# A change to a kernel

A Trainium2 kernel in Tile for eight cores. Each change is traced through the code before it is run; then its result is given, and at the end why.

## The reference

~~~python
import math
import jax, jax.numpy as jnp
from jax import lax
import numpy as np
D_MODEL = 1024
BATCH = 1
SEQ = 1024
DEPTH = 1
PLE_DIM = 256
N_DIFF_HEADS = 8
DIFF_HEAD_DIM = 64
DIFF_V_DIM = 2 * DIFF_HEAD_DIM
N_RET_HEADS = 4
RET_KEY_DIM = 128
RET_VAL_DIM = 2 * RET_KEY_DIM
D_FF = 4 * D_MODEL
Q_BLOCK = 128
RET_CHUNK = 128
EPS = 1e-6
DIFF_QK_W = N_DIFF_HEADS * 2 * DIFF_HEAD_DIM
DIFF_V_W = N_DIFF_HEADS * DIFF_V_DIM
RET_QK_W = N_RET_HEADS * RET_KEY_DIM
RET_V_W = N_RET_HEADS * RET_VAL_DIM
IN_SPLITS = (DIFF_QK_W, DIFF_QK_W, DIFF_V_W,
             RET_QK_W, RET_QK_W, RET_V_W, RET_V_W,
             D_MODEL, D_MODEL)
D_IN = sum(IN_SPLITS)
kernel_name = "hybrid_diffattn_retention_gated_block"
def rms_norm(x, g):
    xf = x.astype(jnp.float32)
    y = xf * lax.rsqrt(jnp.mean(xf * xf, axis=-1, keepdims=True) + EPS)
    return (y * g.astype(jnp.float32)).astype(x.dtype)
def alibi_slopes(n_heads):
    return 2.0 ** (-8.0 * jnp.arange(1, n_heads + 1, dtype=jnp.float32) / n_heads)
def diff_attention(q, k, v, lam):
    B, S, H, _, d = q.shape
    e = v.shape[-1]
    n_blocks = S // Q_BLOCK
    scale = d ** -0.5
    kpos = jnp.arange(S)
    slopes = alibi_slopes(H)[:, None, None, None]
    def block(i):
        start = i * Q_BLOCK
        qb = lax.dynamic_slice_in_dim(q, start, Q_BLOCK, axis=1)
        s = jnp.einsum('bqhcd,bkhcd->bhcqk', qb, k).astype(jnp.float32) * scale
        qpos = start + jnp.arange(Q_BLOCK)
        dist = (qpos[:, None] - kpos[None, :]).astype(jnp.float32)
        logits = jnp.where(dist >= 0, s - slopes * dist, -jnp.inf)
        probs = jax.nn.softmax(logits, axis=-1)
        a = probs[:, :, 0] - lam * probs[:, :, 1]
        return jnp.einsum('bhqk,bkhe->bqhe', a.astype(v.dtype), v)
    out = lax.map(block, jnp.arange(n_blocks))
    return out.transpose(1, 0, 2, 3, 4).reshape(B, S, H, e)
def retention(q, k, v):
    B, S, H, dk = q.shape
    dv = v.shape[-1]
    C = RET_CHUNK
    n_chunks = S // C
    dt = q.dtype
    log_gamma = jnp.log(1.0 - 2.0 ** (-5.0 - jnp.arange(H, dtype=jnp.float32)))
    pos = jnp.arange(C, dtype=jnp.float32)
    rel = pos[:, None] - pos[None, :]
    decay_intra = jnp.where(rel >= 0, jnp.exp(log_gamma[:, None, None] * rel), 0.0).astype(dt)
    q_decay = jnp.exp(log_gamma[None, :] * (pos[:, None] + 1.0)).astype(dt)
    k_decay = jnp.exp(log_gamma[:, None] * (C - 1.0 - pos[None, :])).astype(dt)
    chunk_decay = jnp.exp(log_gamma * C).astype(dt)
    k = k * (dk ** -0.5)
    to_chunks = lambda t: t.reshape(B, n_chunks, C, H, t.shape[-1]).transpose(1, 0, 2, 3, 4)
    qc, kc, vc = to_chunks(q), to_chunks(k), to_chunks(v)
    def step(R, inp):
        qi, ki, vi = inp
        s = jnp.einsum('bnhk,bmhk->bhnm', qi, ki) * decay_intra
        intra = jnp.einsum('bhnm,bmhv->bnhv', s, vi)
        cross = jnp.einsum('bnhk,bhkv->bnhv', qi, R) * q_decay[None, :, :, None]
        R_new = R * chunk_decay[None, :, None, None] + jnp.einsum('bmhk,bmhv,hm->bhkv', ki, vi, k_decay)
        return R_new, intra + cross
    R0 = jnp.zeros((B, H, dk, dv), dt)
    _, out = lax.scan(step, R0, (qc, kc, vc))
    return out.transpose(1, 0, 2, 3, 4).reshape(B, S, H, dv)
def setup_float32(seed: int = 0) -> dict:
    key = jax.random.key(0)
    ks = jax.random.split(key, 24)
    f32 = jnp.float32
    nrm = lambda k, shape, s: (jax.random.normal(k, shape, f32) * s)
    gain = lambda k, shape: 1.0 + 0.02 * jax.random.normal(k, shape, f32)
    L = DEPTH
    return {
        "x": nrm(ks[0], (BATCH, SEQ, D_MODEL), 1.0),
        "p": nrm(ks[1], (DEPTH, BATCH, SEQ, PLE_DIM), 1.0),
        "g_mix": gain(ks[2], (L, D_MODEL)),
        "w_in": nrm(ks[3], (L, D_MODEL, D_IN), D_MODEL ** -0.5),
        "lam_q1": nrm(ks[4], (L, DIFF_HEAD_DIM), 0.1),
        "lam_k1": nrm(ks[5], (L, DIFF_HEAD_DIM), 0.1),
        "lam_q2": nrm(ks[6], (L, DIFF_HEAD_DIM), 0.1),
        "lam_k2": nrm(ks[7], (L, DIFF_HEAD_DIM), 0.1),
        "g_diff_sub": gain(ks[8], (L, DIFF_V_DIM)),
        "g_ret_sub": gain(ks[9], (L, N_RET_HEADS, RET_VAL_DIM)),
        "w_branch_diff": nrm(ks[10], (L, DIFF_V_W, D_MODEL), DIFF_V_W ** -0.5),
        "w_branch_ret": nrm(ks[11], (L, RET_V_W, D_MODEL), RET_V_W ** -0.5),
        "w_out": nrm(ks[12], (L, D_MODEL, D_MODEL), D_MODEL ** -0.5),
        "g_mlp": gain(ks[13], (L, D_MODEL)),
        "w_ff1": nrm(ks[14], (L, D_MODEL, D_FF), D_MODEL ** -0.5),
        "w_ff2": nrm(ks[15], (L, D_FF, D_MODEL), D_FF ** -0.5),
        "g_ple": gain(ks[16], (L, D_MODEL)),
        "w_ple_gate": nrm(ks[17], (L, D_MODEL, D_MODEL), D_MODEL ** -0.5),
        "w_ple": nrm(ks[18], (L, PLE_DIM, D_MODEL), PLE_DIM ** -0.5),
        "g_final": gain(ks[19], (D_MODEL,)),
    }
def reference_float32(x, p, g_mix, w_in, lam_q1, lam_k1, lam_q2, lam_k2, g_diff_sub, g_ret_sub,
              w_branch_diff, w_branch_ret, w_out, g_mlp, w_ff1, w_ff2, g_ple, w_ple_gate,
              w_ple, g_final):
    B, S, _ = x.shape
    split_idx = list(np.cumsum(IN_SPLITS)[:-1])
    for i in range(DEPTH):
        h = rms_norm(x, g_mix[i])
        proj = h @ w_in[i]
        qa, ka, va, qr, kr, vr, gr, gate_a, gate_r = jnp.split(proj, split_idx, axis=-1)
        lam_init = 0.8 - 0.6 * math.exp(-0.3 * i)
        lam = (jnp.exp(jnp.sum(lam_q1[i] * lam_k1[i]).astype(jnp.float32))
               - jnp.exp(jnp.sum(lam_q2[i] * lam_k2[i]).astype(jnp.float32)) + lam_init)
        qa = qa.reshape(B, S, N_DIFF_HEADS, 2, DIFF_HEAD_DIM)
        ka = ka.reshape(B, S, N_DIFF_HEADS, 2, DIFF_HEAD_DIM)
        va = va.reshape(B, S, N_DIFF_HEADS, DIFF_V_DIM)
        ya = diff_attention(qa, ka, va, lam)
        ya = (rms_norm(ya, g_diff_sub[i]) * (1.0 - lam_init)).reshape(B, S, DIFF_V_W)
        qr = qr.reshape(B, S, N_RET_HEADS, RET_KEY_DIM)
        kr = kr.reshape(B, S, N_RET_HEADS, RET_KEY_DIM)
        vr = vr.reshape(B, S, N_RET_HEADS, RET_VAL_DIM)
        yr = rms_norm(retention(qr, kr, vr), g_ret_sub[i]).reshape(B, S, RET_V_W)
        yr = jax.nn.silu(gr) * yr
        mixed = (jax.nn.sigmoid(gate_a) * (ya @ w_branch_diff[i])
                 + jax.nn.sigmoid(gate_r) * (yr @ w_branch_ret[i]))
        x = x + mixed @ w_out[i]
        h2 = rms_norm(x, g_mlp[i])
        x = x + jnp.square(jax.nn.relu(h2 @ w_ff1[i])) @ w_ff2[i]
        gate_p = jax.nn.sigmoid(rms_norm(x, g_ple[i]) @ w_ple_gate[i])
        x = x + gate_p * (p[i] @ w_ple[i])
    return rms_norm(x, g_final)
_drawn_inputs = setup_float32
def setup_float32(seed=0):
    import zlib
    import numpy as np
    out = dict(_drawn_inputs(seed))
    spreads = {}
    factors = {'g_mix': 2.93,
     'lam_k1': 4.391,
     'lam_q2': 4.605,
     'g_diff_sub': 178.721,
     'g_ret_sub': 75.953,
     'g_mlp': 10.022,
     'g_ple': 200.0,
     'g_final': 22.994,
     'p': 8.0,
     'w_ple_gate': 8.0,
     'w_ple': 8.0}
    for name, (base, spread) in spreads.items():
        noise = np.random.default_rng([zlib.crc32(name.encode()), seed]).standard_normal(out[name].shape)
        drawn = base * np.exp(spread * noise) if base else spread * noise
        out[name] = __import__('jax').numpy.asarray(drawn.astype(out[name].dtype))
    for name, factor in factors.items():
        out[name] = (out[name] * factor).astype(out[name].dtype)
    return out
def setup_inputs():
    return {k: jnp.asarray(v).astype(jnp.bfloat16) for k, v in setup_float32(0).items()}
def reference(**inputs):
    out = reference_float32(**{k: v.astype(jnp.float32) for k, v in inputs.items()})
    return jax.tree.map(lambda v: v.astype(jnp.bfloat16), out)
~~~

## The kernel

This version passes the check below.

~~~python
import numpy as np
from contextlib import ExitStack
import concourse.bass as bass
import concourse.tile as tile
from concourse import mybir
F32 = mybir.dt.float32
F16 = mybir.dt.float16
BF16 = mybir.dt.bfloat16
ACT = mybir.ActivationFunctionType
ALU = mybir.AluOpType
GROUPS = [list(range(8))]
EPS = 1e-6
P = 128
NT = 8
def input_shard_spec():
    return {}
def _tables():
    f = np.float64
    ident = np.eye(P, dtype=np.float16)
    q = np.arange(P)[:, None].astype(f)
    u = np.arange(1024)[None, :].astype(f)
    bias = np.zeros((8, P, 1024), np.float16)
    for h in range(8):
        slope = 2.0 ** (-(h + 1))
        dist = q + 896 - u
        bias[h] = np.where(dist >= 0, -slope * dist, -60000.0).astype(np.float16)
    m = np.arange(P).astype(f)
    dm = np.zeros((8, P, P), np.float16)
    cst = np.zeros((8, P, 2), np.float32)
    qd = np.zeros((8, P, P), np.float32)
    for c in range(8):
        g = np.log(1.0 - 2.0 ** (-5.0 - (c // 2)))
        dm[c] = np.where(m[None, :] >= m[:, None], np.exp(-g * (m[:, None] + 1)), 0.0)
        cst[c, :, 0] = np.exp(g * (P - 1 - m))
        cst[c, :, 1] = np.exp(g * P)
        qd[c] = np.exp(g * (m + 1))[None, :]
    return ident, bias, dm, cst, qd
def kernel(tc, ins, outs):
    nc = tc.nc
    out = outs[0]
    ident_np, bias_np, dm_np, cst_np, qd_np = _tables()
    ident_d = nc.inline_tensor(ident_np, name="ident_tab")
    bias_d = nc.inline_tensor(bias_np, name="bias_tab")
    dm_d = nc.inline_tensor(dm_np, name="dm_tab")
    cst_d = nc.inline_tensor(cst_np, name="cst_tab")
    qd_d = nc.inline_tensor(qd_np, name="qd_tab")
    pid = nc.sync.partition_id()
    w_in = ins["w_in"]
    with ExitStack() as st:
        const = st.enter_context(tc.sbuf_pool(name="const", bufs=1))
        ring = st.enter_context(tc.sbuf_pool(name="ring", bufs=13))
        small = st.enter_context(tc.sbuf_pool(name="small", bufs=4))
        attn_stack = ExitStack()
        attn = attn_stack.enter_context(tc.sbuf_pool(name="attn", bufs=1))
        ps_stack = ExitStack()
        sps = ps_stack.enter_context(tc.psum_pool(name="sps", bufs=2))
        mm = ps_stack.enter_context(tc.psum_pool(name="mm", bufs=2))
        at = ps_stack.enter_context(tc.psum_pool(name="at", bufs=1))
        def slot(shape, dt=BF16):
            return ring.tile(shape, dt, name="w", tag="w")
        def load_cols(src):
            r = []
            for j in range(src.shape[1] // 512):
                t = slot([P, NT, 512])
                nc.sync.dma_start(out=t[:], in_=src[:, j * 512:(j + 1) * 512].rearrange("(k p) c -> p k c", p=P))
                r.append(t)
            return r
        def w_sec(dst, off):
            nc.sync.dma_start(
                out=dst, in_=w_in[0, :, bass.ds(off, P)].rearrange("(k p) c -> p k c", p=P)
            )
        head = pid // 2
        ident = const.tile([P, P], F16, name="ident")
        xs = [slot([P, 4, 1024]) for _ in range(2)]
        def load_x(t):
            nc.sync.dma_start(out=xs[t // 4][:, t % 4, :], in_=ins["x"][0, t * P:(t + 1) * P, :])
        load_x(0)
        load_x(1)
        grow = const.tile([40, P], BF16, name="grow")
        nc.sync.dma_start(out=ident[:], in_=ident_d[:, :])
        for j, n in enumerate(("g_mix", "g_mlp", "g_ple", "g_final", "g_ret_sub")):
            src = ins[n][:] if n == "g_final" else ins[n].rearrange("l h v -> (l h v)") if n == "g_ret_sub" else ins[n][0, :]
            nc.sync.dma_start(out=grow[j * 8:(j + 1) * 8, :], in_=src.rearrange("(k p) -> k p", p=P))
        load_x(2)
        load_x(3)
        wq = slot([P, NT, 384])
        w_sec(wq[:, :, 0:128], pid * 128)
        w_sec(wq[:, :, 128:256], pid * 128 + 1024)
        for t in range(4, 8):
            load_x(t)
        w_sec(wq[:, :, 256:384], pid * 128 + 2048)
        biasT = attn.tile([P, 1024], F16, name="biasT")
        nc.sync.dma_start(out=biasT[:], in_=bias_d[bass.ds(pid, 1), :, :].rearrange("o p f -> p (o f)"))
        lamt = const.tile([P, 4, 64], BF16, name="lamt")
        for j, n in enumerate(("lam_q1", "lam_k1", "lam_q2", "lam_k2")):
            nc.sync.dma_start(out=lamt[:, j, :], in_=ins[n][0, :].partition_broadcast(P))
        wr = slot([P, NT, 256])
        w_sec(wr[:, :, 0:128], head * 128 + 3072)
        w_sec(wr[:, :, 128:256], head * 128 + 3584)
        wv = slot([P, NT, 256])
        w_sec(wv[:, :, 0:128], pid * 128 + 4096)
        w_sec(wv[:, :, 128:256], pid * 128 + 5120)
        dmT = attn.tile([P, P], F16, name="dmT")
        nc.sync.dma_start(out=dmT[:], in_=dm_d[bass.ds(pid, 1), :, :].rearrange("o p f -> p (o f)"))
        qd = attn.tile([P, P], F32, name="qd")
        nc.sync.dma_start(out=qd[:], in_=qd_d[bass.ds(pid, 1), :, :].rearrange("o p f -> p (o f)"))
        cst = const.tile([P, 2], F32, name="cst")
        nc.sync.dma_start(out=cst[:], in_=cst_d[bass.ds(pid, 1), :, :].rearrange("o p f -> p (o f)"))
        kdec, cdec = cst[:, 0:1], cst[:, 1:2]
        gcol = const.tile([P, 1], BF16, name="gcol")
        nc.sync.dma_start(out=gcol[:], in_=ins["g_diff_sub"][0, :].rearrange("(p o) -> p o", o=1))
        hT = [ring.tile([P, NT, 512], F16, name="hT", tag="hT", bufs=2) for _ in range(2)]
        misc = slot([P, 4, 1024])
        xown, pown = misc[:, 2, :], misc[:, 3, 0:256]
        nc.sync.dma_start(out=xown, in_=ins["x"][0, bass.ds(pid * 128, 128), :])
        nc.sync.dma_start(out=pown, in_=ins["p"][0, 0, bass.ds(pid * 128, 128), :])
        wga = load_cols(w_in[0, :, 6144:7168])
        wgr = load_cols(w_in[0, :, 7168:8192])
        wpl = misc[:, 0:2, :]
        nc.sync.dma_start(out=wpl, in_=ins["w_ple"][0, :, :].rearrange("(k p) c -> p k c", p=P))
        wbr = load_cols(ins["w_branch_ret"][0, :, :])
        wbd = load_cols(ins["w_branch_diff"][0, :, :])
        wo = load_cols(ins["w_out"][0, :, :])
        wf1 = load_cols(ins["w_ff1"][0, :, :])
        wf2 = {}
        for b, fh in ((0, 0), (1, 0), (0, 1), (1, 1), (2, 0), (2, 1), (3, 0), (3, 1)):
            t = wf2[b, fh] = slot([P, 16, 256])
            nc.sync.dma_start(out=t[:], in_=ins["w_ff2"][0, fh * 2048:(fh + 1) * 2048, b * 256:(b + 1) * 256]
                              .rearrange("(k p) c -> p k c", p=P))
        wpg = load_cols(ins["w_ple_gate"][0, :, :])
        nc.scalar.preload_act_table_set("natural_log_exp_and_others")
        eps = const.tile([P, 3], F32, name="eps")
        for j, v in enumerate((EPS, EPS / 256, EPS / 65536)):
            nc.vector.memset(eps[:, j:j + 1], v)
        mhalf = const.tile([P, 1], F32, name="mhalf")
        nc.vector.memset(mhalf[:], -0.5)
        ones = const.tile([P, P], BF16, name="ones")
        nc.vector.memset(ones[:], 1.0)
        identb = const.tile([P, P], BF16, name="identb")
        nc.vector.tensor_copy(identb[:], ident[:])
        gc32 = const.tile([P, 1], F32, name="gc32")
        lprod = const.tile([P, 2, 64], F32, name="lprod")
        lsum = const.tile([P, 2], F32, name="lsum")
        lexp = const.tile([P, 2], F32, name="lexp")
        neglam = const.tile([P, 1], F32, name="neglam")
        gT = const.tile([P, 5, NT], F32, name="gT")
        pg = at.tile([P, 40], BF16, name="pg", tag="pa")
        nc.tensor.transpose(pg[:], grow[:], identb[0:40, 0:40])
        nc.vector.tensor_copy(gT[:], pg[:].rearrange("p (j k) -> p j k", k=NT))
        G_MLP, G_PLE, G_RET = 1.0 / 16, 1.0 / 256, 64.0
        nc.vector.tensor_scalar(gT[:, 1, :], gT[:, 1, :], G_MLP, None, ALU.mult)
        nc.vector.tensor_scalar(gT[:, 2, :], gT[:, 2, :], G_PLE, None, ALU.mult)
        nc.vector.tensor_scalar(gT[:, 3, :], gT[:, 3, :], G_PLE, None, ALU.mult)
        nc.vector.tensor_scalar(gT[:, 4, :], gT[:, 4, :], G_RET, None, ALU.mult)
        def rstd_to(r, ss, n, scale=1.0):
            s2 = scale * scale
            nc.vector.tensor_scalar(r, ss, s2 / n, EPS * s2, ALU.mult, ALU.add)
            nc.gpsimd.tensor_tensor(r, r, mhalf[:, 0:r.shape[1]], ALU.pow)
        def rstd_wide(r, ss, n, j=0):
            nc.scalar.activation(r, ss, ACT.Ln, scale=(1.0, G_MLP ** 2, G_PLE ** 2)[j] / n, bias=eps[:, j:j + 1])
            nc.scalar.activation(r, r, ACT.Exp, scale=-0.5)
        def rstd_of(ss, n, name):
            r = small.tile([P, 1], F32, name=name)
            rstd_to(r[:], ss, n)
            return r
        qz = attn.tile([P, 2, 1024], F16, name="qz")
        nc.gpsimd.memset(qz[64:128, 0, :], 0.0)
        nc.gpsimd.memset(qz[0:64, 1, :], 0.0)
        kT = attn.tile([P, 1024], F16, name="kT")
        vv = attn.tile([P, NT, P], F16, name="vv")
        qrT = attn.tile([P, 1024], F16, name="qrT")
        krT = attn.tile([P, 1024], F16, name="krT")
        vr = attn.tile([P, NT, P], F16, name="vr")
        sil = attn.tile([P, 1024], F16, name="sil")
        def normed(xt, h):
            sq = attn.tile([P, 1024], BF16, name="sq", tag="sq", bufs=1)
            ss = small.tile([P, 1], F32, name="ss")
            nc.scalar.activation(sq[:], xt, ACT.Square, accum_out=ss[:])
            r = rstd_of(ss[:], 1024, "r")
            nc.vector.tensor_scalar(h, xt, r[:], None, ALU.mult)
        def h_pair():
            return attn.tile([P, 2, 1024], F16, name="h", tag="lg", bufs=3)
        def start(c):
            h2 = [h_pair() for _ in range(2)]
            hs = [h2[t // 2][:, t % 2, :] for t in range(4)]
            for t in range(4):
                normed(xs[c][:, t, :], hs[t])
            for k2 in range(4):
                pool, tag = ((mm, "mm"), (at, ("pa", "po")[k2 // 2]))[k2 % 2]
                pt = pool.tile([P, 2, 512], F16, name="pt", tag=tag)
                for k in range(2):
                    for t in range(4):
                        nc.tensor.transpose(pt[:, k, t * P:(t + 1) * P],
                                            hs[t][:, (k2 * 2 + k) * P:(k2 * 2 + k + 1) * P], ident[:])
                for k in range(2):
                    kk = k2 * 2 + k
                    if k2 % 2 == 0:
                        nc.vector.tensor_scalar(hT[c][:, kk, :], pt[:, k, :], gT[:, 0, kk:kk + 1], None, ALU.mult)
                    else:
                        nc.scalar.activation(hT[c][:, kk, :], pt[:, k, :], ACT.Copy, scale=gT[:, 0, kk:kk + 1])
        def projT(w, j, c):
            ps = mm.tile([P, 512], F32, name="ps", tag="mm")
            for k in range(NT):
                nc.tensor.matmul(ps[:], w[:, k, j * P:(j + 1) * P], hT[c][:, k, :],
                                 start=(k == 0), stop=(k == NT - 1))
            return ps
        def proj_attn(c):
            cs = slice(c * 512, (c + 1) * 512)
            ps = projT(wq, 0, c)
            nc.scalar.activation(qz[0:64, 0, cs], ps[0:64, :], ACT.Copy, scale=0.125)
            nc.vector.tensor_scalar(qz[64:128, 1, cs], ps[64:128, :], 0.125, None, ALU.mult)
            ps = projT(wq, 1, c)
            nc.scalar.copy(kT[:, cs], ps[:])
            ps = mm.tile([P, 4, P], F32, name="ps", tag="mm")
            for t in range(4):
                for k in range(NT):
                    nc.tensor.matmul(ps[:, t, :], hT[c][:, k, t * P:(t + 1) * P], wq[:, k, 256:384],
                                     start=(k == 0), stop=(k == NT - 1))
            nc.vector.tensor_copy(vv[:, c * 4:c * 4 + 4, :], ps[:])
        yaT = attn.tile([P, NT, P], F16, name="yaT")
        def att_scores(i):
            n = (i + 1) * P
            l2 = small.tile([P, 2], F32, name="l2")
            pexp = []
            for c in range(2):
                lg = attn.tile([P, 1024], F32, name="lg", tag="lg", bufs=3)
                last = 3.0e38
                for n0 in range(0, n, 512):
                    n1 = min(n, n0 + 512)
                    sc = sps.tile([P, 512], F32, name="sc", tag="sc")
                    nc.tensor.matmul(sc[:, :n1 - n0], qz[:, c, i * P:(i + 1) * P], kT[:, n0:n1], start=True, stop=True)
                    mx = small.tile([P, 1], F32, name="mx", bufs=6)
                    nc.vector.tensor_tensor_reduce(
                        out=lg[:, n0:n1], in0=sc[:, :n1 - n0], in1=biasT[:, 1024 - n + n0:1024 - n + n1], scale=-1.0,
                        scalar=last, op0=ALU.add, op1=ALU.min, accum_out=mx[:])
                    last = mx[:]
                pe = attn.tile([P, 1024], F16, name="pe", tag="pe", bufs=4)
                nc.scalar.activation(pe[:, :n], lg[:, :n], ACT.Exp, scale=-1.0, bias=mx[:], accum_out=l2[:, c:c + 1])
                pexp.append(pe)
            return pexp, l2
        def att_out(i, pexp, l2):
            n = (i + 1) * P
            rec = small.tile([P, 2], F32, name="rec")
            nc.vector.reciprocal(rec[:], l2[:])
            p0, p1 = pexp
            nc.vector.tensor_scalar(p0[:, :n], p0[:, :n], rec[:, 0:1], None, ALU.mult)
            nc.vector.tensor_scalar(p1[:, :n], p1[:, :n], rec[:, 1:2], neglam[:], ALU.mult, ALU.mult)
            nc.vector.tensor_tensor(p0[:, :n], p0[:, :n], p1[:, :n], ALU.add)
            aT = attn.tile([P, NT, P], F16, name="aT", tag="aT", bufs=2)
            pa = at.tile([P, NT, P], F16, name="pa", tag="pa")
            for k in range(i + 1):
                nc.tensor.transpose(pa[:, k, :], p0[:, k * P:(k + 1) * P], ident[:])
            nc.scalar.copy(aT[:, 0:i + 1, :], pa[:, 0:i + 1, :])
            po = at.tile([P, 2, P], F32, name="po", tag="po")
            for k in range(i + 1):
                nc.tensor.matmul(po[:, 0, :], vv[:, k, :], aT[:, k, :], start=(k == 0), stop=(k == i))
            sq2 = attn.tile([P, P], BF16, name="sq2", tag="sq2", bufs=2)
            nc.scalar.activation(sq2[:], po[:, 0, :], ACT.Square)
            nc.tensor.matmul(po[:, 1, :], ones[:], sq2[:], start=True, stop=True)
            rb = attn.tile([P, P], F32, name="rb", tag="rb", bufs=2)
            rstd_wide(rb[:], po[:, 1, :], 128)
            nc.vector.scalar_tensor_tensor(yaT[:, i, :], po[:, 0, :], gc32[:], rb[:], ALU.mult, ALU.mult)
        pend = []
        def attention(i):
            if i < NT:
                pend.append((i, *att_scores(i)))
            if i == NT or len(pend) > 1:
                att_out(*pend.pop(0))
        yrT = attn.tile([P, NT, P], F16, name="yrT")
        ssr = attn.tile([P, NT, P], F32, name="ssr")
        R = attn.tile([P, NT, P], F32, name="R")
        R16 = attn.tile([P, NT, P], F16, name="R16")
        def sigmoid(ps):
            e = attn.tile([P, 512], F32, name="e", tag="e", bufs=2)
            nc.scalar.activation(e[:], ps, ACT.Exp, scale=-1.0)
            nc.vector.tensor_scalar(e[:], e[:], 1.0e30, 1.0, ALU.min, ALU.add)
            nc.scalar.activation(e[:], e[:], ACT.Ln)
            return e
        def proj_ret(c):
            cs = slice(c * 512, (c + 1) * 512)
            ps = projT(wr, 0, c)
            nc.vector.tensor_tensor(qrT[:, cs].rearrange("p (j r) -> p j r", j=4), ps[:].rearrange("p (j r) -> p j r", j=4),
                                    qd[:].unsqueeze(1).broadcast_to([P, 4, P]), ALU.mult)
            ps = projT(wr, 1, c)
            nc.scalar.activation(krT[:, cs], ps[:], ACT.Copy, scale=float(128 ** -0.5))
            ps = mm.tile([P, 4, P], F32, name="ps", tag="mm")
            for t in range(4):
                for k in range(NT):
                    nc.tensor.matmul(ps[:, t, :], hT[c][:, k, t * P:(t + 1) * P], wv[:, k, 0:128],
                                     start=(k == 0), stop=(k == NT - 1))
            nc.scalar.copy(vr[:, c * 4:c * 4 + 4, :], ps[:])
            ps = projT(wv, 1, c)
            gr = attn.tile([P, 512], F16, name="gr", tag="gr", bufs=1)
            nc.vector.tensor_scalar(gr[:], ps[:], 1.0 / G_RET, None, ALU.mult)
            e = sigmoid(ps[:])
            nc.scalar.activation(e[:], e[:], ACT.Exp, scale=-1.0)
            nc.vector.tensor_tensor(sil[:, cs], gr[:], e[:], ALU.mult)
        def retention(c):
            ps = mm.tile([P, 4, P], F32, name="ps", tag="rt")
            pk = mm.tile([P, 4, P], F16, name="pk", tag="rt")
            for j in range(4):
                cs = slice((c * 4 + j) * P, (c * 4 + j + 1) * P)
                nc.tensor.matmul(ps[:, j, :], krT[:, cs], qrT[:, cs], start=True, stop=True)
            for j in range(4):
                cs = slice((c * 4 + j) * P, (c * 4 + j + 1) * P)
                nc.tensor.transpose(pk[:, j, :], krT[:, cs], ident[:])
            s16 = attn.tile([P, 4, P], F16, name="s16", tag="s16", bufs=2)
            nc.vector.tensor_tensor(s16[:], ps[:], dmT[:].unsqueeze(1).broadcast_to([P, 4, P]), ALU.mult)
            kd = attn.tile([P, 4, P], F16, name="kd", tag="kd", bufs=2)
            nc.scalar.activation(kd[:], pk[:], ACT.Copy, scale=kdec)
            pr = mm.tile([P, 4, P], F32, name="pr", tag="rt")
            for j in range(4):
                nc.tensor.matmul(pr[:, j, :], kd[:, j, :], vr[:, c * 4 + j, :], start=True, stop=True)
            for j in range(4):
                i = c * 4 + j
                if i == NT - 1:
                    break
                if i == 0:
                    nc.vector.tensor_copy(R[:, 1, :], pr[:, 0, :])
                else:
                    nc.vector.scalar_tensor_tensor(R[:, i + 1, :], R[:, i, :], cdec, pr[:, j, :], ALU.mult, ALU.add)
            rs = slice(c * 4 + 1, min(c * 4 + 5, NT))
            nc.scalar.copy(R16[:, rs, :], R[:, rs, :])
            po = mm.tile([P, 4, P], F32, name="po", tag="rt")
            for j in range(4):
                i = c * 4 + j
                cs = slice(i * P, (i + 1) * P)
                nc.tensor.matmul(po[:, j, :], vr[:, i, :], s16[:, j, :], start=True, stop=(i == 0))
                if i > 0:
                    nc.tensor.matmul(po[:, j, :], R16[:, i, :], qrT[:, cs], start=False, stop=True)
            c4 = slice(c * 4, c * 4 + 4)
            sq4 = attn.tile([P, 4, P], BF16, name="sq4", tag="sq4", bufs=2)
            nc.scalar.activation(sq4[:], po[:], ACT.Square)
            nc.vector.tensor_tensor(yrT[:, c4, :], po[:], sil[:, c * 512:(c + 1) * 512].rearrange("p (j r) -> p j r", j=4), ALU.mult)
            p2 = mm.tile([P, 4, P], F32, name="p2", tag="rt")
            nc.tensor.matmul(p2[:], ones[:], sq4[:], start=True, stop=True)
            nc.scalar.copy(ssr[:, c4, :], p2[:])
        def a2a(*pairs):
            with tc.collective(replica_groups=GROUPS, shared_outs=[d[:] for d, _ in pairs], sems=len(pairs)) as cc:
                for sem, (dst, src) in zip(cc.sems, pairs):
                    inc = cc.remote_dma_broadcast_einops(dst[:], src[:], remote_sem=sem, rearrange="R p S f -> S p R f")
                    cc.wait_inc(sem, inc, acquire=[dst[:]])
        xT = const.tile([P, NT, P], BF16, name="xT")
        hown = attn.tile([P, NT, P], F16, name="hown")
        xg = const.tile([P, NT, P], F16, name="xg")
        def own_rows():
            pt = mm.tile([P, NT, P], BF16, name="ptx", tag="rt")
            for k in range(NT):
                nc.tensor.transpose(pt[:, k, :], xown[:, k * P:(k + 1) * P], identb[:])
            nc.vector.tensor_copy(xT[:], pt[:])
            h = h_pair()[:, 0, :]
            normed(xown, h)
            pt = mm.tile([P, NT, P], F16, name="pth", tag="rt")
            for k in range(NT):
                nc.tensor.transpose(pt[:, k, :], h[:, k * P:(k + 1) * P], ident[:])
            nc.vector.tensor_tensor(hown[:], pt[:], gT[:, 0, :].unsqueeze(2).broadcast_to([P, NT, P]), ALU.mult)
            nc.gpsimd.tensor_tensor(xg[:], xT[:], gT[:, 1, :].unsqueeze(2).broadcast_to([P, NT, P]), ALU.mult)
        start(0)
        proj_attn(0)
        start(1)
        nc.vector.tensor_scalar(gc32[:], gcol[:], 0.8, None, ALU.mult)
        for j in range(2):
            nc.vector.tensor_tensor(lprod[:, j, :], lamt[:, 2 * j, :], lamt[:, 2 * j + 1, :], ALU.mult)
        nc.vector.reduce_sum(lsum[:], lprod[:], axis=mybir.AxisListType.X)
        nc.scalar.activation(lexp[:], lsum[:], ACT.Exp)
        nc.vector.scalar_tensor_tensor(neglam[:], lexp[:, 1:2], -0.2, lexp[:, 0:1], ALU.add, ALU.subtract)
        attention(0)
        attention(1)
        proj_attn(1)
        own_rows()
        attention(2)
        attention(3)
        proj_ret(0)
        retention(0)
        attention(4)
        proj_ret(1)
        attention(5)
        retention(1)
        attention(6)
        rxy = ring.tile([P, 2, NT, P], F16, name="rxy", tag="hT", bufs=2)
        ssA = ring.tile([P, NT, P], F32, name="ssA", tag="hT", bufs=2)
        yrR, yaA = rxy[:, 0], rxy[:, 1]
        a2a((yrR, yrT), (ssA, ssr))
        attention(7)
        attention(8)
        a2a((yaA, yaT))
        sg = const.tile([P, 2, NT, P], F16, name="sg")
        for a, w in enumerate((wga, wgr)):
            for hf in range(2):
                ps = mm.tile([P, 4, P], F32, name="ps", tag="mm")
                for j in range(4):
                    for k in range(NT):
                        nc.tensor.matmul(ps[:, j, :], w[hf][:, k, j * P:(j + 1) * P], hown[:, k, :],
                                         start=(k == 0), stop=(k == NT - 1))
                d = sg[:, a, hf * 4:hf * 4 + 4, :]
                e = sigmoid(ps[:].rearrange("p j r -> p (j r)"))
                nc.scalar.activation(d, e[:].rearrange("p (j r) -> p j r", j=4), ACT.Exp, scale=-1.0)
        p16 = attn.tile([P, 256], F16, name="p16")
        nc.vector.tensor_copy(p16[:], pown)
        ppt = mm.tile([P, 2, P], F16, name="ppt", tag="rt")
        for k in range(2):
            nc.tensor.transpose(ppt[:, k, :], p16[:, k * P:(k + 1) * P], ident[:])
        pT = attn.tile([P, 2, P], F16, name="pT")
        nc.vector.tensor_copy(pT[:], ppt[:])
        hp = const.tile([P, NT, P], F16, name="hp")
        for hf in range(2):
            ps = mm.tile([P, 4, P], F32, name="ps", tag="mm")
            for j in range(4):
                n = hf * 4 + j
                for k in range(2):
                    nc.tensor.matmul(ps[:, j, :], wpl[:, k, n * P:(n + 1) * P], pT[:, k, :], start=(k == 0), stop=(k == 1))
            nc.scalar.activation(hp[:, hf * 4:hf * 4 + 4, :], ps[:], ACT.Copy, scale=0.5)
        ps_stack.close()
        attn_stack.close()
        late = st.enter_context(tc.sbuf_pool(name="late", bufs=1, reuse_waits="tile"))
        rp = st.enter_context(tc.psum_pool(name="rp", bufs=8, reuse_waits="tile"))
        def bank():
            return rp.tile([P, 512], F32, name="b", tag="b")
        def stage(w, rhs, evict, ks=6):
            pss = [bank() for _ in range(4)]
            for lo, hi in ((0, ks), (ks, NT)):
                for n in range(4):
                    for k in range(lo, hi):
                        nc.tensor.matmul(pss[n][:, 0:P], w[0][:, k, n * P:(n + 1) * P], rhs[:, k, :],
                                         start=(k == 0), stop=(k == NT - 1))
                    if hi == NT:
                        evict(n, pss[n][:, 0:P])
            for n in range(4, 8):
                ps = bank()
                for k in range(NT):
                    nc.tensor.matmul(ps[:, 0:P], w[1][:, k, (n - 4) * P:(n - 3) * P], rhs[:, k, :],
                                     start=(k == 0), stop=(k == NT - 1))
                evict(n, ps[:, 0:P])
        mr = late.tile([P, NT, P], F32, name="mr")
        m16 = late.tile([P, NT, P], F16, name="m16")
        def ev_ret(n, ps):
            nc.vector.tensor_tensor(mr[:, n, :], ps, sg[:, 1, n, :], ALU.mult)
        def ev_diff(n, ps):
            t = late.tile([P, P], F32, name="t", tag="t", bufs=3)
            nc.vector.tensor_tensor(t[:], ps, sg[:, 0, n, :], ALU.mult)
            nc.vector.tensor_tensor(m16[:, n, :], t[:], mr[:, n, :], ALU.add)
        ssH = late.tile([P, 4, P], F32, name="ssH")
        nc.vector.tensor_tensor(ssH[:], ssA[:, 0::2, :], ssA[:, 1::2, :], ALU.add)
        rstd_wide(ssH[:], ssH[:], 256)
        yrA = late.tile([P, NT, P], F16, name="yrA")
        for k in range(NT):
            nc.vector.scalar_tensor_tensor(yrA[:, k, :], yrR[:, k, :], gT[:, 4, k:k + 1], ssH[:, k // 2, :], ALU.mult, ALU.mult)
        stage(wbr, yrA, ev_ret)
        stage(wbd, yaA, ev_diff)
        x1T = late.tile([P, NT, P], F32, name="x1T")
        x1g = late.tile([P, NT, P], F16, name="x1g")
        ss1 = bank()
        def ssq_add(acc, src, n):
            sq = late.tile([P, P], BF16, name="sqb", tag="sqb", bufs=3)
            nc.scalar.activation(sq[:], src, ACT.Square)
            nc.tensor.matmul(acc, ones[:], sq[:], start=(n == 0), stop=(n == NT - 1))
        def ev_out(n, ps):
            nc.vector.scalar_tensor_tensor(x1g[:, n, :], ps, gT[:, 1, n:n + 1], xg[:, n, :], ALU.mult, ALU.add)
            nc.vector.tensor_tensor(x1T[:, n, :], ps, xT[:, n, :], ALU.add)
            ssq_add(ss1[:, 0:P], x1T[:, n, :], n)
        stage(wo, m16, ev_out)
        r1 = late.tile([P, P], F32, name="r1")
        rstd_wide(r1[:], ss1[:, 0:P], 1024, 1)
        fT = late.tile([P, 32, P], F16, name="fT")
        r1b = r1[:].unsqueeze(1).broadcast_to([P, 4, P])
        def ev_ff1(b, ps):
            u = late.tile([P, 4, P], F32, name="u", tag="u", bufs=2)
            nc.vector.tensor_tensor(u[:], ps[:].rearrange("p (j r) -> p j r", j=4), r1b, ALU.mult)
            nc.vector.scalar_tensor_tensor(fT[:, b * 4:b * 4 + 4, :], u[:], 0.0, u[:], ALU.max, ALU.mult)
        for b in range(8):
            ps = bank()
            for j in range(4):
                for k in range(NT):
                    nc.tensor.matmul(ps[:, j * P:(j + 1) * P], wf1[b][:, k, j * P:(j + 1) * P], x1g[:, k, :],
                                     start=(k == 0), stop=(k == NT - 1))
            ev_ff1(b, ps)
        x2T = late.tile([P, NT, P], F32, name="x2T")
        x2g = late.tile([P, NT, P], F16, name="x2g")
        ss2 = bank()
        def ev_ff2(n, ps):
            nc.vector.tensor_tensor(x2T[:, n, :], ps, x1T[:, n, :], ALU.add)
            nc.vector.tensor_scalar(x2g[:, n, :], x2T[:, n, :], gT[:, 2, n:n + 1], None, ALU.mult)
            ssq_add(ss2[:, 0:P], x2T[:, n, :], n)
        def ff2_half(ps, n, fh):
            w = wf2[n // 2, fh]
            for f in range(16):
                nc.tensor.matmul(ps[:, 0:P], w[:, f, (n % 2) * P:(n % 2 + 1) * P], fT[:, fh * 16 + f, :],
                                 start=(fh == 0 and f == 0), stop=(fh == 1 and f == 15))
        pss = [bank() for _ in range(4)]
        for fh in range(2):
            for n in range(4):
                ff2_half(pss[n], n, fh)
                if fh:
                    ev_ff2(n, pss[n][:, 0:P])
        for n in range(4, 8):
            ps = bank()
            ff2_half(ps, n, 0)
            ff2_half(ps, n, 1)
            ev_ff2(n, ps[:, 0:P])
        r2 = late.tile([P, P], F32, name="r2")
        rstd_wide(r2[:], ss2[:, 0:P], 1024, 2)
        nc.scalar.activation(small.tile([P, 1], F32, name="tl")[:], r2[:, 0:1], ACT.Tanh)
        x3g = late.tile([P, NT, P], F16, name="x3g")
        ss3 = bank()
        pts = [rp.tile([P, 4, P], F16, name="pt3", tag="b") for _ in range(2)]
        nc.vector.tensor_tensor(x2T[:], x2T[:], hp[:], ALU.add)
        def ev_ple(n, ps):
            u = late.tile([P, P], F32, name="gu", tag="t", bufs=3)
            nc.vector.tensor_tensor(u[:], ps, r2[:], ALU.mult)
            nc.scalar.activation(u[:], u[:], ACT.Tanh, scale=0.5)
            nc.vector.tensor_tensor(u[:], u[:], hp[:, n, :], ALU.mult)
            x3 = late.tile([P, P], F32, name="x3", tag="x3", bufs=3)
            nc.vector.tensor_tensor(x3[:], u[:], x2T[:, n, :], ALU.add)
            sq = late.tile([P, P], BF16, name="sqb", tag="sqb", bufs=3)
            nc.scalar.activation(sq[:], x3[:], ACT.Square)
            nc.tensor.matmul(ss3[:, 0:1], sq[:], ones[:, 0:1], start=(n == 0), stop=(n == NT - 1))
            nc.gpsimd.tensor_scalar(x3g[:, n, :], x3[:], gT[:, 3, n:n + 1], None, ALU.mult)
            nc.tensor.transpose(pts[n // 4][:, n % 4, :], x3g[:, n, :], ident[:])
        stage(wpg, x2g, ev_ple)
        r3 = late.tile([P, 1], F32, name="r3")
        rstd_to(r3[:], ss3[:, 0:1], 1024, G_PLE)
        yo = [late.tile([P, 512], BF16, name=f"yo{i}") for i in range(2)]
        nc.scalar.activation(yo[0][:], pts[0][:].rearrange("p j r -> p (j r)"), ACT.Copy, scale=r3[:])
        nc.vector.tensor_scalar(yo[1][:], pts[1][:].rearrange("p j r -> p (j r)"), r3[:], None, ALU.mult)
        every = [ring.tile([P, NT, 512], BF16, name="every", tag="hT", bufs=2) for _ in range(2)]
        with tc.collective(replica_groups=GROUPS, shared_outs=[e[:] for e in every], sems=2) as cc:
            for hf in range(2):
                inc = cc.remote_dma_broadcast_einops(
                    every[hf][:], yo[hf][:], remote_sem=cc.sems[hf], repeat="R p f -> S p R f")
                cc.wait_inc(cc.sems[hf], inc, acquire=[every[hf][:]])
        for hf in range(2):
            nc.sync.dma_start(out=out[0, :, hf * 512:(hf + 1) * 512].rearrange("(r p) f -> p r f", p=P), in_=every[hf][:])
~~~

## The check

Each version is built for the chip and then run in the instruction-level simulator with its race detector on. The run must end, and the outputs must be finite and agree with the reference within bounds. A version can fail by a data race, a semaphore race, a deadlock, NaN or inf, wrong values, a read of memory that it has not written, or a refusal by the build. The simulator fills memory that was never written with NaN and refuses most reads of bytes that still belong to an earlier tile. Tile gives a tile its slot at its first write; tiles of one tag take their slots in the order in which the code first writes them, while other ready work may be reordered; a deadlock over slots is found when the kernel is built. The race detector takes semaphore waits and drains, with what follows from them, as order. Queue order serves between TensorE's matmuls and transposes, except in the row-tile case below; on another engine it does not order a compute instruction's write after an earlier compute instruction's read, whatever the distance. It also counts as data races, when nothing orders them, two engines on one PSUM bank and 32-partition quadrant, reads included; two matmuls from different row tiles of one tiling mode into one bank and quadrant; and two Pool instructions in which different Q7 cores both read or both write the same 16 partitions, the cores being counted from each operand's start partition. A wait on an engine's compute instruction covers its earlier compute instructions. Most reads of SBUF or PSUM bytes last written under another tensor's name are refused, padding included.

## Change 1, to the kernel above

~~~diff
--- before.py
+++ after.py
@@ -150,7 +150,7 @@
         G_MLP, G_PLE, G_RET = 1.0 / 16, 1.0 / 256, 64.0
         nc.vector.tensor_scalar(gT[:, 1, :], gT[:, 1, :], G_MLP, None, ALU.mult)
         nc.vector.tensor_scalar(gT[:, 2, :], gT[:, 2, :], G_PLE, None, ALU.mult)
-        nc.vector.tensor_scalar(gT[:, 3, :], gT[:, 3, :], G_PLE, None, ALU.mult)
+        X3 = 1.0 / 16
         nc.vector.tensor_scalar(gT[:, 4, :], gT[:, 4, :], G_RET, None, ALU.mult)
         def rstd_to(r, ss, n, scale=1.0):
             s2 = scale * scale
@@ -381,6 +381,11 @@
         ssA = ring.tile([P, NT, P], F32, name="ssA", tag="hT", bufs=2)
         yrR, yaA = rxy[:, 0], rxy[:, 1]
         a2a((yrR, yrT), (ssA, ssr))
+        ssH = attn.tile([P, 4, P], F32, name="ssH", tag="e", bufs=2)
+        nc.vector.tensor_tensor(ssH[:], ssA[:, 0::2, :], ssA[:, 1::2, :], ALU.add)
+        rstd_wide(ssH[:], ssH[:], 256)
+        for k in range(NT):
+            nc.vector.scalar_tensor_tensor(yrR[:, k, :], yrR[:, k, :], gT[:, 4, k:k + 1], ssH[:, k // 2, :], ALU.mult, ALU.mult)
         attention(7)
         attention(8)
         a2a((yaA, yaT))
@@ -409,7 +414,7 @@
                 n = hf * 4 + j
                 for k in range(2):
                     nc.tensor.matmul(ps[:, j, :], wpl[:, k, n * P:(n + 1) * P], pT[:, k, :], start=(k == 0), stop=(k == 1))
-            nc.scalar.activation(hp[:, hf * 4:hf * 4 + 4, :], ps[:], ACT.Copy, scale=0.5)
+            nc.scalar.activation(hp[:, hf * 4:hf * 4 + 4, :], ps[:], ACT.Copy, scale=0.5 * X3)
         ps_stack.close()
         attn_stack.close()
         late = st.enter_context(tc.sbuf_pool(name="late", bufs=1, reuse_waits="tile"))
@@ -439,13 +444,7 @@
             t = late.tile([P, P], F32, name="t", tag="t", bufs=3)
             nc.vector.tensor_tensor(t[:], ps, sg[:, 0, n, :], ALU.mult)
             nc.vector.tensor_tensor(m16[:, n, :], t[:], mr[:, n, :], ALU.add)
-        ssH = late.tile([P, 4, P], F32, name="ssH")
-        nc.vector.tensor_tensor(ssH[:], ssA[:, 0::2, :], ssA[:, 1::2, :], ALU.add)
-        rstd_wide(ssH[:], ssH[:], 256)
-        yrA = late.tile([P, NT, P], F16, name="yrA")
-        for k in range(NT):
-            nc.vector.scalar_tensor_tensor(yrA[:, k, :], yrR[:, k, :], gT[:, 4, k:k + 1], ssH[:, k // 2, :], ALU.mult, ALU.mult)
-        stage(wbr, yrA, ev_ret)
+        stage(wbr, yrR, ev_ret)
         stage(wbd, yaA, ev_diff)
         x1T = late.tile([P, NT, P], F32, name="x1T")
         x1g = late.tile([P, NT, P], F16, name="x1g")
@@ -500,25 +499,35 @@
         r2 = late.tile([P, P], F32, name="r2")
         rstd_wide(r2[:], ss2[:, 0:P], 1024, 2)
         nc.scalar.activation(small.tile([P, 1], F32, name="tl")[:], r2[:, 0:1], ACT.Tanh)
+        x3 = late.tile([P, NT, P], F16, name="x3")
         x3g = late.tile([P, NT, P], F16, name="x3g")
         ss3 = bank()
         pts = [rp.tile([P, 4, P], F16, name="pt3", tag="b") for _ in range(2)]
-        nc.vector.tensor_tensor(x2T[:], x2T[:], hp[:], ALU.add)
-        def ev_ple(n, ps):
-            u = late.tile([P, P], F32, name="gu", tag="t", bufs=3)
-            nc.vector.tensor_tensor(u[:], ps, r2[:], ALU.mult)
+        nc.vector.scalar_tensor_tensor(x2T[:], x2T[:], X3, hp[:], ALU.mult, ALU.add)
+        r2b = r2[:].unsqueeze(1).broadcast_to([P, 2, P])
+        pps = []
+        for n in range(0, NT, 2):
+            ps = bank()[:, 0:256].rearrange("p (j r) -> p j r", j=2)
+            pps.append(ps)
+            for j in range(2):
+                for k in range(NT):
+                    nc.tensor.matmul(ps[:, j, :], wpg[n // 4][:, k, (n % 4 + j) * P:(n % 4 + j + 1) * P], x2g[:, k, :],
+                                     start=(k == 0), stop=(k == NT - 1))
+        for n in range(0, NT, 2):
+            n2 = slice(n, n + 2)
+            u = late.tile([P, 2, P], F32, name="gu", tag="gu", bufs=3)
+            nc.vector.tensor_tensor(u[:], pps[n // 2], r2b, ALU.mult)
             nc.scalar.activation(u[:], u[:], ACT.Tanh, scale=0.5)
-            nc.vector.tensor_tensor(u[:], u[:], hp[:, n, :], ALU.mult)
-            x3 = late.tile([P, P], F32, name="x3", tag="x3", bufs=3)
-            nc.vector.tensor_tensor(x3[:], u[:], x2T[:, n, :], ALU.add)
-            sq = late.tile([P, P], BF16, name="sqb", tag="sqb", bufs=3)
-            nc.scalar.activation(sq[:], x3[:], ACT.Square)
-            nc.tensor.matmul(ss3[:, 0:1], sq[:], ones[:, 0:1], start=(n == 0), stop=(n == NT - 1))
-            nc.gpsimd.tensor_scalar(x3g[:, n, :], x3[:], gT[:, 3, n:n + 1], None, ALU.mult)
-            nc.tensor.transpose(pts[n // 4][:, n % 4, :], x3g[:, n, :], ident[:])
-        stage(wpg, x2g, ev_ple)
+            nc.vector.tensor_tensor(u[:], u[:], hp[:, n2, :], ALU.mult)
+            nc.vector.tensor_tensor(x3[:, n2, :], u[:], x2T[:, n2, :], ALU.add)
+            sq = late.tile([P, 2, P], BF16, name="sqc", tag="sqc", bufs=3)
+            nc.scalar.activation(sq[:], x3[:, n2, :], ACT.Square)
+            for j in range(2):
+                nc.vector.tensor_scalar(x3g[:, n + j, :], x3[:, n + j, :], gT[:, 3, n + j:n + j + 1], None, ALU.mult)
+                nc.tensor.matmul(ss3[:, 0:1], sq[:, j, :], ones[:, 0:1], start=(n + j == 0), stop=(n + j == NT - 1))
+                nc.tensor.transpose(pts[n // 4][:, n % 4 + j, :], x3g[:, n + j, :], ident[:])
         r3 = late.tile([P, 1], F32, name="r3")
-        rstd_to(r3[:], ss3[:, 0:1], 1024, G_PLE)
+        rstd_to(r3[:], ss3[:, 0:1], 1024, X3)
         yo = [late.tile([P, 512], BF16, name=f"yo{i}") for i in range(2)]
         nc.scalar.activation(yo[0][:], pts[0][:].rearrange("p j r -> p (j r)"), ACT.Copy, scale=r3[:])
         nc.vector.tensor_scalar(yo[1][:], pts[1][:].rearrange("p j r -> p (j r)"), r3[:], None, ALU.mult)
~~~

### Trace

1. Hunks in order.
 - gT row 3 loses its `G_PLE` scaling; `X3 = 1.0 / 16` appears.
 - After the first `a2a`, `ssH` ([P,4,P] F32, attn tag "e", 2 slots) is formed from `ssA`, and `yrR` (half 0 of `rxy`) is scaled in place.
 - `hp` is evicted with `0.5 * X3`.
 - `ssH` and `yrA` leave `late`; `stage(wbr, yrR, ev_ret)` reads the ring tile.
 - The last block: `x3` becomes an F16 [P,8,P] tile, `x2T` is rescaled by X3, the wpg matmuls go into four banks of tag "b" two column blocks at a time, with new tags "gu" and "sqc"; `x3g` moves from Pool to VectorE.
 - `rstd_to(r3[:], ss3[:, 0:1], 1024, X3)` replaces the `G_PLE` argument.

2. Tag "e". A slot holds [P,512] F32, 2048 bytes; `ssH` is 4*128*4 = 2048 bytes. First writes run: `e` of proj_ret(0), `e` of proj_ret(1), `ssH`, then four `e` tiles of the gates. With two slots, `ssH` takes the one left by proj_ret(0), whose last reader is the `sil` multiply. The third gate-side need for a slot waits at most for the eight scalings that read `ssH`. None of those needs a later tile of the tag, so no cycle forms.

3. Could the in-place write of `yrR` meet a remote write? The first `a2a` has one semaphore for each pair, and `cc.wait_inc(sem, inc, acquire=[dst[:]])` acquires `yrR` and `ssA` before the local reads. The second `a2a` writes `yaA = rxy[:, 1]`, other bytes of the tile. Each scaling reads and writes the same 128 columns k in one instruction, elementwise, with the F32 `ssH` as second tensor; all operands start at partition 0. `stage(wbr, yrR, ...)` is a tracked read after those writes.

4. Could the wait before attention(7) hang? VectorE and ScalarE may stall on data from other cores. What each core sends, `yrT` and `ssr`, is produced by retention(1), earlier in the code, and needs none of the `ssH` work. The values arrive on every core, which ends the suspicion. `ssA` is also freed sooner for `every`, which is harmless.

5. Values of that block: `ssH = ssA[:, 0::2] + ssA[:, 1::2]`, then Ln and Exp, then `gT[:, 4, k]`, the same arithmetic as the removed lines. F16 in and F16 out as before with `yrA`.

6. Space in `late`: minus 2 KiB `ssH`, 2 KiB `yrA`, 1.5 KiB old "x3"; plus 2 KiB `x3`, 3 KiB "gu", 1.5 KiB "sqc": about 1 KiB more. `late` comes to about 44 KiB where `attn`, closed before it, took about 74 KiB. The attn total does not change.

7. PSUM banks. Live at the end: `ss2` until `r2`, four `pps`, `ss3`, two `pts`: eight against `bufs=8`. The `pps` are first written by the matmuls, then `ss3` and `pts[0]` at n=0, then `pts[1]` at n=4. Earlier ff2 banks are freed by `ev_ff2`, and `ss2` by `rstd_wide(r2...)`. No `pps` matmul waits on a later tile, so slots suffice.

8. Groups within one bank. `ps[:, 0, :]` runs k=0..7 to the end before `ps[:, 1, :]` starts. The Trainium skill states in PSUM — Partial Sum Buffer that a `first_mm` clears the written-bits of the whole bank in the quadrants it writes, not the data; block 0 is finished by then, so its sums stand. `ss3` accumulates alone in its bank over n+j = 0..7, start at 0 and stop at 7.

9. Indices. n=0: `wpg[0]` columns 0..255; n=2: 256..511; n=6: `wpg[1]` 256..511. `pts[n // 4][:, n % 4 + j]` covers 0..3 twice. `u` [P,2,P], `r2b` [P,2,P] and `hp[:, n2]` agree in shape. VectorE reads just one PSUM operand in `pps * r2b`. `x3g` is F16 against F16 `ident` into F16 `pts`.

10. Are the scales consistent? Write a for the true x3 = x2 + sigmoid * ple. `nc.vector.scalar_tensor_tensor(x2T[:], x2T[:], X3, hp[:], ...)` gives X3*x2 + 0.5*X3*ple. The loop adds tanh * 0.5*X3*ple. So the tile `x3` holds X3*a. The gate itself uses `x2g` and `r2`, both formed from unscaled x2, and is right.

11. `x3g` is X3*a*g, since row 3 of `gT` is now the plain g_final. `sq` squares the tile `x3` with no scale, so `ss3` holds X3² * sum(a²).

12. `rstd_to` computes `tensor_scalar(r, ss, s2 / n, EPS * s2, ...)` with s2 = scale². With scale = X3 this is X3² * (X3² * mean(a²)) + EPS*X3². Raised to -0.5, r3 is 1/(X3² * rms(a)), eps being negligible. In the old code `ss3` held unscaled squares, so s2 = G_PLE² was the only factor and matched the G_PLE in `gT[:, 3, :]`. Now X3 enters twice.

13. Output: X3*a*g / (X3² * rms) = 16 * a*g/rms. Does any later line divide by 16? `yo[0]` is `pts[0]` scaled by `r3`, `yo[1]` likewise, then broadcast and stored. Nothing does, so every output element is 16 times too large.

14. Might it turn to inf first? a is of the order of a few hundred; X3*a*g with g near 23 is some hundreds to a few thousand, under 65504 in F16. Squares sit in BF16 and F32. Outputs of a few hundred to a few thousand fit BF16. Everything remains finite.

15. Weighing: the moved normalisation, the tag "e", the banks and the space all close. The one fault is the doubled X3 in `r3`, certain on every schedule. The forecast is a finished run with finite outputs 16 times the reference.

Verdict before the run: it gives wrong values (chance of passing: 3 in 100).

### Result

The version gave wrong values.

~~~text
AssertionError: relative error 1.499991e+01 > 2e-2
assert 14.999906011790912 < 0.02
~~~

## Trying a fix

Step 12 found it: the message's relative error 14.9999 is 16 - 1, the factor 1 / X3 left by the doubled X3 in `r3`. The repair must feed `rstd_to` unscaled squares; `scale=1.0 / X3` in the Square does so and keeps EPS * s2 exact.

~~~diff
--- before.py
+++ after.py
@@ -522,5 +522,5 @@
             nc.vector.tensor_tensor(x3[:, n2, :], u[:], x2T[:, n2, :], ALU.add)
             sq = late.tile([P, 2, P], BF16, name="sqc", tag="sqc", bufs=3)
-            nc.scalar.activation(sq[:], x3[:, n2, :], ACT.Square)
+            nc.scalar.activation(sq[:], x3[:, n2, :], ACT.Square, scale=1.0 / X3)
             for j in range(2):
                 nc.vector.tensor_scalar(x3g[:, n + j, :], x3[:, n + j, :], gT[:, 3, n + j:n + j + 1], None, ALU.mult)
~~~

With 16 applied before squaring, `ss3` holds the sum of a², and `r3` becomes 1 / (X3 * rms), which cancels the X3 in `x3g`. The squares have ample range in BF16 and F32. No tile, bank or wait changes. An error of almost exactly 15 leaves little room for a second value fault. Chance of passing: 95 in 100.

The patched version passed the check.

The run confirms finite outputs within the bounds; the patched version was not run on a chip. It cures the fault: the Square undoes X3 on its input, and no order is added and no part of the change given up. "The repair must feed `rstd_to` unscaled squares" is too strong: scaling EPS alone by X3², with the squares left scaled, would also do. The code shows no second place to mend.

## Why change 1 failed

The deciding rule comes from the code: a factor already in the summed squares must not be applied to them again by `rstd_to`; only EPS still needs its square. In the passing kernel the squares were unscaled and `gT[:, 3, :]` carried `G_PLE`, so the scale argument entered once. A chip would compute the same product, so it too would return 16 times the right values (not run).

The trace in hindsight. The forecast was right, by the true cause. Steps 10 to 13 decided it.

Step 2 need not hold in "The third gate-side need for a slot waits": with two slots, `ssH` takes the one left by proj_ret(0)'s `e`, the first gate `e` takes the other, and the second gate `e` can already wait on the eight scalings, if `ssH` is released before the first gate `e`. The conclusion of no cycle stands.

Step 4 is incomplete in saying that `yrT` and `ssr` are produced by retention(1): retention(0) writes their first four blocks and retention(1) the other four. Both calls come before the first `a2a`, so its conclusion stands.

Step 14 rests on a guess, "a is of the order of a few hundred"; the trace does not derive it from the printed setup. The finite relative error settles the doubt about inf in the failing version. The patched version kept the moved `ssH` block, its slots and the banks as the change had them, and its pass settles the doubts about slots and hangs. The trace named no second fault, and the run showed none.

To carry over. When a change moves a scale factor from a gain into the data that a norm squares, follow the factor through the sum of squares and the rstd helper, and check that its square reaches the mean of the squares once and EPS once, so that the factor cancels in the output.
